# A change to a kernel

A Trainium2 kernel in raw Bass. Each change is traced through the code before it is run; then its result is given, and at the end why.

## The inputs

From the reference program:

~~~python
D_MODEL = 1024
BATCH = 1
SEQ = 512
DEPTH = 2
GRID_W = 64
CTX_LEN = 256
D_MIX = D_MODEL
D_RWKV = D_MIX // 4
RWKV_HEAD_DIM = 64
RWKV_HEADS = D_RWKV // RWKV_HEAD_DIM
DECAY_LORA = 64
ICL_LORA = 64
D_CONV = D_MIX // 4
CONV_WIDTH = 3
D_ATTN = D_MIX // 2
DIFF_HEAD_DIM = 64
DIFF_V_DIM = 2 * DIFF_HEAD_DIM
DIFF_HEADS = D_ATTN // DIFF_V_DIM
Q_BLOCK = 128
ROPE_THETA = 10000.0
ROPE_AXIS_DIM = DIFF_HEAD_DIM // 2
NORM_EPS = 1e-6
RWKV_GN_EPS = 64e-5
IN_SPLITS = (D_RWKV, D_RWKV, D_RWKV, DECAY_LORA, DECAY_LORA, ICL_LORA, ICL_LORA, D_RWKV,
             D_CONV, D_CONV, D_CONV, D_CONV,
             D_ATTN, D_ATTN, D_ATTN, D_ATTN)
D_IN = 4 * D_RWKV + 2 * DECAY_LORA + 2 * ICL_LORA + 4 * D_CONV + 4 * D_ATTN
CHUNK = 64
N_LEFT_CHUNKS = 8
BAND = (N_LEFT_CHUNKS + 1) * CHUNK
HEAD_DIM = 64
N_HEADS_A = 8
N_HEADS_B = 8
A_W = N_HEADS_A * HEAD_DIM
B_W = N_HEADS_B * HEAD_DIM
MIX_W = A_W + B_W
REL_CLIP = 256
LRU_WIDTH = D_MODEL
LRU_BLOCKS = 4
CONV_WIDTH_2 = 4
def setup_inputs(seed=0):
    out = dict(first_inputs(seed))
    for name, value in second_inputs(seed + 1).items():
        if name != "x":
            out[name + "_2"] = value
    return out
def setup_inputs(seed=0):
    import zlib
    import numpy as np
    out = dict(_drawn_inputs(seed))
    spreads = {}
    factors = {'rwkv_w_up': 5.761,
     'rwkv_ln_g': 3.906,
     'rwkv_ln_b': 30.235,
     'diff_subln_g': 2.734,
     'rg_b_a_2': 58.555,
     'rg_b_i_2': 27.394}
    for name, (base, spread) in spreads.items():
        noise = np.random.default_rng([zlib.crc32(name.encode()), seed]).standard_normal(out[name].shape)
        drawn = base * np.exp(spread * noise) if base else spread * noise
        out[name] = __import__('jax').numpy.asarray(drawn.astype(out[name].dtype))
    for name, factor in factors.items():
        out[name] = (out[name] * factor).astype(out[name].dtype)
    return out
~~~

## The kernel

This version passes the check below. Parts that the changes do not touch are left out, as marked.

~~~python
import itertools
import math
from contextlib import ExitStack
import numpy as np
import concourse.bass as bass
from concourse import mybir
ALU = mybir.AluOpType
ACT = mybir.ActivationFunctionType
AXX = mybir.AxisListType.X
F32 = mybir.dt.float32
F32R = mybir.dt.float32r
P = 128
D = 1024
NB = D // P
SEQ, CTX = 512, 256
TOK = SEQ + CTX
NT = TOK // P
DEPTH = 2
# ... lines 19 to 25 left out
C_CONV = 1280
# ... lines 27 to 32 left out
    at, out = start, {}
# ... lines 34 to 39 left out
def constant_columns():
    cols, parts = {}, []
    def put(name, a):
        cols[name] = (sum(p.shape[1] for p in parts), a.shape[1])
        parts.append(a.astype(np.float32))
# ... lines 45 to 52 left out
    for d in range(2):
        before = t[:, None] < s[None, :] if d == 0 else t[:, None] > s[None, :]
        put(f"seen{d}", np.concatenate([before, before | (t[:, None] == s[None, :])], 1))
    lev = []
    for j in range(6):
        for d in range(2):
            r, c = t[:, None] >> j, s[None, :] >> j
            same = (r >> 1) == (c >> 1)
            lev.append(same & ((r & 1) == 1) & ((c & 1) == 0) if d == 0 else same & ((r & 1) == 0) & ((c & 1) == 1))
# ... lines 62 to 74 left out
def build_program(nc, t, out):
    with ExitStack() as ctx:
# ... lines 77 to 86 left out
        hhi = place("hhi", [P, NB, TOK], F32R)
        hlo = place("hlo", [P, NB, TOK], F32R)
# ... lines 89 to 122 left out
        def S(name):
            if name not in sems:
                sems[name] = ctx.enter_context(nc.semaphore(name))
            return sems[name]
        totals = {}
        class Signal:
            def __init__(self, name, total):
                self.sem, self.base = S(name), totals.get(name, 0)
                totals[name] = self.base + total
            def at(self, n):
                return self.base + n
        SEGS = {TOK: [(0, 512), (512, TOK)], SEQ: [(0, 512)]}
        stages = []
        def add_stage(name, body, iters, ntok, rhs, outs):
            st = dict(name=name, body=body, iters=iters, ntok=ntok, rhs=rhs, outs=outs, U=len(body), no=len(outs))
            if stages:
                l = stages[-1]
                st["g0"], st["o0"] = l["g0"] + l["U"] * l["iters"], l["o0"] + l["no"] * l["iters"]
                l["next"] = body[0]
            else:
                st["g0"], st["o0"] = 0, 0
            st["next"] = None
            assert st["U"] % 2 == 0 and st["no"] % 2 == 0
            stages.append(st)
# ... lines 147 to 151 left out
        def turns(st):
            n, lo = st["iters"], 1 if st["g0"] == 0 or "ready" in st or "ramp" in st or "first" in st or "late" in st or "begun" in st else 0
# ... lines 154 to 168 left out
        def sp_stage(sp, st):
            def do(i, last):
                for u, (v, k0, kb, c0, cstep, o, first, fin) in enumerate(st["body"]):
                    g = i * st["U"] + (st["g0"] + u)
                    wait_pos(sp, S("w_split"), g - 1)
                    sp.dma_start(wraw[:, u % 2, 0:kb, :], v[:, k0:k0 + kb, bass.ds(i * cstep + c0, P)]) \
                        .then_inc(S(f"w_landed{u % 2}"), 16)
            run_turns(sp, st, do)
# ... lines 177 to 192 left out
        def split_and_evac(eng, which, part, st):
            def do(i, last):
                for u, desc in enumerate(st["body"]):
                    nxt = st["body"][(u + 1) % st["U"]]
                    if u == st["U"] - 1 and last:
                        nxt = st["next"]
                    if nxt is not None and not ("begun" in st and isinstance(i, int) and i == 0 and u == 0) and not ("ramp" in st and isinstance(i, int) and i == 0 and (u == 0 or "spare" in st)):
# ... lines 200 to 203 left out
                    if desc[7] and st["outs"][o][0] == which:
# ... lines 205 to 207 left out
                        if "begun" in st and isinstance(i, int) and i == 0:
# ... lines 209 to 216 left out
        def pe_ramp(pe, st, ramp, accs, rhs, n):
            pe.wait_ge(S("w_split"), st["g0"] + 2)
            for k in range(8):
                if k == 7:
                    ramp.pe_sum(pe, 7)
                pe.wait_ge(*ramp.ready(k))
# ... lines 223 to 232 left out
        def pe_stage(pe, st):
            def do(i, last):
# ... lines 235 to 238 left out
                for u, (v, k0, kb, c0, cstep, o, first, fin) in enumerate(st["body"]):
                    if "first" in st and isinstance(i, int) and i == 0 and u == 0:
                        st["first"](pe, st)
                        continue
                    if "begun" in st and isinstance(i, int) and i == 0:
                        st["begun"](pe, st, u)
# ... lines 245 to 249 left out
                    if first and not spare:
                        wait_pos(pe, S(f"evac_done{o % 2}"), i * (st["no"] // 2) + (st["o0"] // 2 + o // 2))
                    rhi, rlo = st["rhs"]
                    for s0, s1 in SEGS[st["ntok"]]:
                        acc = PW[o % 2][:, s0 + SEQ:s1 + SEQ] if spare else PW[o % 2][:, s0:s1]
                        for k in range(kb):
                            if "late" in st and isinstance(i, int) and i == 0 and (u, k) in st["late"]:
                                pe.wait_ge(*st["late"][u, k])
                            if "ready" in st and isinstance(i, int) and i == 0 and u == 0 and s0 == 0:
                                pe.wait_ge(*st["ready"](k))
                            a, b = first and k == 0, fin and k == kb - 1
                            pe.matmul(acc, wh[:, k, :], rhi[:, k0 + k, s0:s1], start=a, stop=False)
                            pe.matmul(acc, wl[:, k, :], rhi[:, k0 + k, s0:s1], start=False, stop=False)
                            last_mm = pe.matmul(acc, wh[:, k, :], rlo[:, k0 + k, s0:s1], start=False, stop=b)
                    last_mm.then_inc(S("w_used"), 1)
            run_turns(pe, st, do)
# ... lines 266 to 272 stand in the diff
                self.st = add_stage(name, self.body, 1, 0, rhs, [])
                self.segs = []
                for i, u in enumerate(units):
# ... lines 276 to 281 stand in the diff
                self.where = {(s[0], s[1]): i for i, s in enumerate(self.segs)}
            def chunks(self, u):
                return sum(u_["kb"] if s1 - s0 > 256 else u_["kb"] // 2 for u_ in [self.units[u]]
                           for s0, s1 in u_["segs"])
            def ks(self, i):
                u, j, s0, s1, last = self.segs[i]
                kb = self.units[u]["kb"]
                return [(k,) for k in range(kb)] if s1 - s0 > 256 else [(k, k + 1) for k in range(0, kb, 2)]
            def bank_of(self, i):
# ... lines 291 to 296 stand in the diff
                                                           else i // 2)),)
            def pe_ramp(self, e):
                rhi, rlo = self.rhs
                e.wait_ge(S("w_split"), self.st["g0"] + 2)
                for k in range(8):
                    e.wait_ge(*self.ready(k))
                    for i, (u, j, s0, s1, last) in enumerate(self.segs[:self.ramp]):
# ... lines 304 to 309 left out
                        elif k == 7:
                            ins.then_inc(self.full.sem, 1)
                    yield
                for _ in range(self.chunks(0) + self.chunks(1) - 8):
                    yield
            def evacuated(self, u, j=0):
                i = self.where[u, j]
                return self.free[i % 2].sem, self.free[i % 2].at(i // 2 + 1)
            def sp(self, sp):
                sp_stage(sp, self.st)
            def pe(self, e):
                rhi, rlo = self.rhs
                g0 = self.st["g0"]
                if self.ready:
                    yield from self.pe_ramp(e)
                for i, (u, j, s0, s1, last) in enumerate(self.segs):
                    if i < self.ramp:
                        continue
                    k0, kb = self.units[u]["k0"], self.units[u]["kb"]
                    acc = bank(i % 2)[:, 0:s1 - s0]
                    if j == 0:
                        e.wait_ge(S("w_split"), g0 + u + 1)
                    for wait in self.freed(i):
                        e.wait_ge(*wait)
                    for ks in self.ks(i):
                        for k in ks:
                            e.matmul(acc, whi[:, u % 2, k, :], rhi[:, k0 + k, s0:s1], start=k == 0, stop=False)
                            e.matmul(acc, wlo[:, u % 2, k, :], rhi[:, k0 + k, s0:s1], start=False, stop=False)
                            ins = e.matmul(acc, whi[:, u % 2, k, :], rlo[:, k0 + k, s0:s1], start=False, stop=k == kb - 1)
                        if ks[-1] == kb - 1:
                            if last:
                                ins.then_inc(S("w_used"), 1)
                            else:
                                ins.then_inc(self.full.sem, 1)
                        yield
            def after(self, u):
                if u + 1 < len(self.body):
                    return self.body[u + 1]
                return self.st["next"] if self.split_next else None
            def evac(self, a, i):
                u, j, s0, s1, last = self.segs[i]
                if last:
                    a.wait_ge(S("w_used"), self.st["g0"] + u + 1)
                else:
                    a.wait_ge(self.full.sem, self.full.at(self.full_before[i] + 1))
                self.units[u]["evac"](a, s0, s1, bank(self.bank_of(i))[:, 0:s1 - s0]).then_inc(self.free[i % 2].sem, 1)
            def act(self, a):
                for i, (u, j, s0, s1, last) in enumerate(self.segs):
                    for c in range(len(self.ks(i))):
                        if c == 0 and i:
                            self.evac(a, i - 1)
                        if c == 1 and j == 0 and not (self.ready and u == 0):
# ... lines 362 to 365 left out
                self.evac(a, len(self.segs) - 1)
                yield
            def dve(self, v):
                for i, (u, j, s0, s1, last) in enumerate(self.segs):
                    for c in range(len(self.ks(i))):
                        if c == 2 and j == 0 and not (self.ready and u == 0):
# ... lines 372 to 378 left out
        phases = []
        def phase(name, **engines):
            phases.append(engines)
# ... lines 382 to 418 left out
        def sp_rows(sp):
            def rows(i, at, ap, n):
                sp.dma_start(VR[at:at + n, i, :], ap).then_inc(S("vec_rows"), 16)
# ... lines 422 to 446 left out
            for l in range(DEPTH):
                sp.dma_start(lamb[:, l, :], t["diff_lambda"][l].rearrange("a b -> (a b)").unsqueeze(0)
                              .to_broadcast([P, 256])).then_inc(S("lam_rows"), 16)
        N_ROWS = 16 * (12 * DEPTH + 9)
        def sp_inputs(sp):
            for dst, src in ((const[:, 0:NEARLY], t["const"][:, 0:NEARLY]),
                             (crow[0:8, :], t["c"][0].rearrange("(k p) -> k p", p=P)),
                             (crow[8:16, :], t["c_ctx"].rearrange("(k p) -> k p", p=P))):
                sp.dma_start(dst, src).then_inc(S("first_inputs"), 16)
            for T in range(NT):
                src = t["x"][0, T * P:(T + 1) * P, :] if T < 4 else t["ctx"][0, (T - 4) * P:(T - 3) * P, :]
                sp.dma_start(xtok[:, T, :], src).then_inc(S(f"x_landed{T}"), 16)
            sp_rows(sp)
# ... lines 460 to 540 left out
        def dve_inputs(dve):
# ... lines 542 to 576 left out
            def low(b):
                dve.wait_ge(rooted.sem, rooted.at(b + 1))
                dve.tensor_tensor(hlo[:, b, :], htmp[:, b % 2, :], hhi[:, b, :].bitcast(F32), ALU.subtract) \
                   .then_inc(low_done.sem, 1)
            for b in range(NB):
                if b % 4 == 0:
                    dve_first_scales(dve, b // 4)
                for s, (s0, s1) in enumerate(SEGS[TOK]):
# ... lines 585 to 627 left out
        def act_inputs(act):
# ... lines 629 to 654 left out
            def rounded(b):
                act.wait_ge(S("h_scaled"), b + 1)
                act.activation(hhi[:, b, :], htmp[:, b % 2, :], ACT.Copy).then_inc(rooted.sem, 1)
# ... lines 658 to 676 left out
        def stream_phase(*sts, before=(), pe=None, dve=None, act=None):
            for what in ("ready", "first", "begun"):
                if before and what in before[-1]:
                    sts[0][what] = before[-1][what]
            def engine(which, stage, after):
                def run(e):
                    for part in before:
                        if which in part:
                            part[which](e)
                    for st in sts:
                        stage(e, st)
                    if after:
                        after(e)
                return run
            more = {"pool": lambda pool: [part["pool"](pool) for part in before if "pool" in part]} \
                if any("pool" in part for part in before) else {}
            phase(sts[0]["name"], sp=engine("sp", sp_stage, None), **more, pe=engine("pe", pe_stage, pe),
                  act=engine("act", lambda e, st: split_and_evac(e, "act", hi_part, st), act),
                  dve=engine("dve", lambda e, st: split_and_evac(e, "dve", lo_part, st), dve))
# ... lines 696 to 734 left out
        def post_norm(name, m, last, ntok, gcol):
            segs = SEGS[ntok]
# ... lines 737 to 742 left out
            def pe(e):
                for s0, s1 in segs:
                    ins = e.matmul(PW[2][:, s0:s1], ones, last[:, s0:s1], start=False, stop=True)
                ins.then_inc(summed.sem, 1)
                spin(e, 7, 24)
# ... lines 748 to 761 left out
        def pre_norm(name, ntok, gcol, shift, xnew=None, into=None):
            segs = SEGS[ntok]
            to_hi, to_lo = into or (hhi, hlo)
            ns = len(segs)
# ... lines 766 to 785 left out
            def pe(e):
                for b in range(NB):
                    e.wait_ge(made.sem, made.at(b + 1))
                    for s0, s1 in segs:
                        ins = e.matmul(PW[3][:, s0:s1], ones, sq[:, b % 2, s0:s1], start=b == 0, stop=b == NB - 1)
                    ins.then_inc(summed.sem, 1)
                spin(e, 5, 20)
# ... lines 793 to 810 left out
            return dict(pe=pe, act=act, dve=dve, ready=lambda k: (low_done.sem, low_done.at(k + 1)))
        class Ramp:
            def __init__(self, name, m, last, gpost, gpre, into):
                self.m, self.last, self.gpost, self.gpre, self.into = m, last, gpost, gpre, into
                spare = lambda j: xT[:, 2 * j:2 * j + 2, SEQ:TOK]
                self.root1, self.rstd, self.work = spare(0), spare(1), spare(2)
                self.sq = arena(f"sq_{name}", [P, 4, SEQ], off=57 * K1)
                self.tmp = arena(f"branch_{name}", [P, 2, SEQ], off=65 * K1)
                (self.summed1, self.rooted1, self.xnew, self.squared, self.summed,
                 self.rounded, self.low, self.rooted) = (Signal(n_, c) for n_, c in (
                     ("post_summed", 1), ("post_rooted", 1), ("post_x", NB), ("pre_squares", NB),
                     ("pre_summed", NB), ("pre_rounded", NB), ("pre_low", NB), ("pre_rooted", 1)))
            def ready(self, k):
# ... lines 824 to 826 left out
            def pe(self, e):
                e.matmul(PW[2][:, 0:SEQ], ones, self.last[:, 0:SEQ], start=False, stop=True).then_inc(self.summed1.sem, 1)
                spin(e, 7, 24)
# ... lines 830 to 873 left out
        def split_mix(ntok):
            hr, low_done = Signal("mix_rounded", NB), Signal("mix_low", NB)
            def act(a):
                for b in range(NB):
                    a.activation(hhi[:, b, 0:ntok], mix[:, b, 0:ntok], ACT.Copy).then_inc(hr.sem, 1)
# ... lines 879 to 883 left out
            return dict(act=act, dve=dve, ready=lambda k: (low_done.sem, low_done.at(k + 1)))
        def conv_mixer(l, full, before, late=None):
# ... lines 886 to 892 left out
            units = [dict(w=kview(t["w_in"][l]), k0=0, kb=8, col=C_CONV + P * j, segs=SEGS[n],
                          evac=put(j, ACT.Silu if j >= 6 else ACT.Copy)) for hp in range(2) for j in (2 + hp, 4 + hp, hp, 6 + hp)]
            dense = Dense(f"conv{l}", units, (hhi, hlo), ready=before[-1]["ready"])
            def evacuated(v, i):
                for j in range(len(units[i]["segs"])):
                    v.wait_ge(*dense.evacuated(i, j))
# ... lines 899 to 921 left out
            for i in range(8):
                for c in range(dense.chunks(i)):
                    order.append(("unit", i))
                    if i in (2, 6) and c == 3:
                        order.append(("conv", i // 4))
                    if i == 4 and c == 3:
                        order.append(("gated", 0))
                    if late and i and c == 2:
                        order.append(("turned", MFIRST + i - 1))
                    if late and c == 10:
                        order.append(("rows", MFIRST + i))
                    if late and i == 1 and c == 3:
                        order.append(("lambdas", 0))
            order.append(("unit", 8))
            if late:
                order.append(("turned", MFIRST + 7))
            order.append(("gated", 1))
            def pe_program(e):
                for part in before:
                    part["pe"](e)
                units_ = dense.pe(e)
                for name, i in order:
                    if name == "unit":
                        next(units_, None)
# ... lines 946 to 949 left out
            def act_program(a):
                for part in before:
                    part["act"](a)
                    if part is before[0] and not late:
                        hi_part(a, 0, dense.st, 1, dense.body[1])
                units_ = dense.act(a)
                for name, i in order:
                    if name == "unit":
                        next(units_, None)
                    elif name == "rows":
                        act_mod_rows(a, i)
            def dve_program(v):
                if not late:
                    lo_part(v, 0, dense.st, 1, dense.body[1])
                for part in before:
                    part["dve"](v)
                units_ = dense.dve(v)
                for name, i in order:
                    if name == "unit":
                        next(units_, None)
                    elif name == "conv":
                        dve_conv(v, i)
                    elif name == "gated":
# ... lines 973 to 978 left out
            def sp_program(sp):
                for part in before:
                    if "sp" in part:
                        part["sp"](sp)
                dense.sp(sp)
            phase(f"conv{l}", sp=sp_program, pe=pe_program, act=act_program, dve=dve_program,
                  **({"pool": pool_inputs} if late else {}))
        def attention(l, full):
            n = TOK if full else SEQ
            w = kview(t["w_in"][l])
            q, k, vch, vtok = (arena(f"a{n_}{l}", [P, 2, TOK], off=6 * j * K1) for j, n_ in enumerate("qkvt"))
# ... lines 990 to 998 left out
            HS = 6 if full else 4
            steps = [(h, qt) for h in range(4) for qt in range(HS)]
            ns = len(steps)
# ... lines 1002 to 1011 left out
            nf = 4 * (2 if full else 1)
            ns2 = 2 * ns - (8 if full else 0)
            sc_, mx, ex, cb_, tr, at, vt, vk, pv, osq, osum, ort, omix, roped = (
                Signal(f"attn_{nm}", c) for nm, c in (
                    ("scores", 2 * ns), ("max", 2 * ns), ("exps", 2 * ns), ("combined", ns), ("turned", ns2),
                    ("AT", ns2), ("vturn", 8), ("vtok", 8), ("out", nf), ("out_read", nf), ("sums", nf), ("root", nf),
                    ("normed", nf), ("roped", 8)))
            units = []
            for h in range(4):
                for j, (dest, c0, m) in enumerate(((q, C_AQ, n), (k, C_AK, TOK), (vch, C_AV, TOK))):
                    ev = ringed(dest, h, *((sc_, 2 * HS * (h - 1)), (sc_, 2 * HS * (h - 1)), (vt, 2 * (h - 1)))[j])
                    units.append(dict(w=w, k0=0, kb=8, col=c0 + P * h, segs=SEGS[m], evac=ev))
            for h in range(4):
                units.append(dict(w=w, k0=0, kb=8, col=C_AZ + P * h, segs=SEGS[n], evac=put(z, h)))
            dense = Dense(f"attn{l}", units, (hhi, hlo))
            def evacuated(e, u):
                for j in range(len(units[u]["segs"])):
                    e.wait_ge(*dense.evacuated(u, j))
            def final_of(h, is_ctx):
                return 2 * h + is_ctx if full else h
            def turns_before(i):
                return sum(1 if steps[x][1] >= 4 else 2 for x in range(i))
# ... lines 1034 to 1156 left out
            def dve_rope(v, h, which):
                x = (q, k)[which][:, h % 2, 0:SEQ]
                v.wait_ge(*dense.evacuated(3 * h + which))
# ... lines 1160 to 1166 left out
            def after_slot(s):
                h, x = s // HS, s % HS
                if full:
# ... lines 1170 to 1173 left out
            def real(job):
                return 0 <= job[1] < 4
            per_slot = [0] * (ns + 4)
            at_chunk = {}
            done = sum(dense.chunks(u) for u in range(3))
            lead = done
            for h in range(4):
                nxt = range(3 * (h + 1), 3 * (h + 2)) if h < 3 else range(12, 16)
                total = sum(dense.chunks(u) for u in nxt)
# ... lines 1183 to 1185 left out
            for u in range(12):
                if u % 3 < 2:
                    at_chunk[c + 9 if u else 9] = ("rope", u // 3, u % 3)
                c += dense.chunks(u)
            order, c = [], 0
            def chunks(m):
                nonlocal c
                for _ in range(m):
                    order.append(("unit", c, 0))
                    if c in at_chunk:
                        order.append(at_chunk[c])
                    c += 1
            chunks(lead - 3)
            order.append(("scores", 0, 0))
# ... lines 1200 to 1218 stand in the diff
                        if 1 <= i <= ns:
                            pe_turn(e, i - 1, name == "second")
                    elif name == "values":
                        pe_values(e, i, x)
# ... lines 1223 to 1226 left out
            def act_program(a):
                a.preload_act_table_set("natural_log_exp_and_others")
                units_ = dense.act(a)
                for name, i, x in order:
                    if name == "unit":
                        next(units_, None)
                    elif name == "first":
                        if 1 <= i <= ns:
                            act_at(a, i - 1, 0)
                        if i < ns:
                            act_exps(a, i)
                    elif name == "second":
                        if 1 <= i <= ns:
# ... lines 1240 to 1246 left out
            def dve_program(v):
                units_ = dense.dve(v)
                for name, i, x in order:
                    if name == "unit":
                        next(units_, None)
                    elif name == "rope":
                        dve_rope(v, i, x)
                    elif name == "scores":
                        dve_max(v, i)
                    elif name == "first":
                        if i < ns:
# ... lines 1258 to 1275 stand in the diff
            col = lambda name, i: VC[:, l, LROW[name] + i:LROW[name] + i + 1]
            r = arena(f"r{l}", [P, 2, TOK])
            k = arena(f"k{l}", [P, 2, TOK], off=6 * K1)
            v_ = arena(f"v{l}", [P, 2, TOK], off=12 * K1)
# ... lines 1280 to 1314 left out
            def put(dest, o, func=ACT.Copy):
                def ev(a, s0, s1, acc):
                    if dest is lora and o == 0 and s0 == 0:
                        a.wait_ge(*gates["done"])
                    return a.activation(dest[:, o, s0:s1], acc, func)
                return ev
# ... lines 1321 to 1327 stand in the diff
            def pe_up(e, kind, hp):
                if kind == 0 and hp == 0:
                    e.wait_ge(s_wup.sem, s_wup.at(32))
                if hp == 0:
                    evacuated(e, kind)
# ... lines 1333 to 1433 left out
            pe_jobs = {(1, 3): [(pe_up, 0, 0)], (1, 10): [(pe_up, 0, 1)], (2, 4): [(pe_up, 1, 0)], (2, 11): [(pe_up, 1, 1)],
# ... lines 1435 to 1437 left out
                       (9, dense.chunks(9) - 1): [(lambda e: pe_scores(e, 0, 0),)]}
            act_jobs = {(1, 6): [(act_sigmoids, 0, 0)], (2, 1): [(act_sigmoids, 0, 1)], (2, 7): [(act_sigmoids, 1, 0)],
                        (3, 2): [(act_sigmoids, 1, 1)], (5, 8): [(act_root,)], (9, 0): [(lambda a: act_first_decays(a),)]}
            dve_jobs = {(0, 0): [(dve_first,)], (1, 8): [(dve_scan_decays, 0)], (2, 6): [(dve_scan_decays, 1)],
                        (4, 3): [(dve_squares,)], (4, 10): [(dve_bound, 0)], (5, 5): [(dve_bound, 1)], (5, 11): [(dve_kk,)],
                        (6, 3): [(dve_vtok, 0), (dve_vtok, 1)], (6, 5): [(dve_vtok, 2)], (6, 6): [(dve_vtok, 3)],
# ... lines 1444 to 1463 stand in the diff
                keys_and_queries(pool, 0, 0)
                arena2_free(pool)
            def arena2_free(e):
                e.wait_ge(S("w_used"), dense.st["g0"] + len(stream_units))
# ... lines 1468 to 1476 left out
            def has_y(j):
                return full or j >= 2
# ... lines 1479 to 1482 left out
            mb, mk, unit, xt, ab_out, kw_out = (count(n_, m_) for n_, m_ in (
                ("mb", 2), ("mk", 2), ("unit", 1), ("xt", 1), ("ab_out", 2), ("kw_out", 2)))
            T_made, T_out, X_made, X_out = (count(n_, m_) for n_, m_ in (("T", 12), ("T_out", 12), ("X", 10), ("X_out", 10)))
            xa, xa_out, gq, G_out = (count(n_, m_) for n_, m_ in (("xa", 1), ("xa_out", 2), ("gq", 1), ("G_out", 1)))
            first_y = 0 if full else 2
# ... lines 1488 to 1522 left out
            def pe_p1(e, j, lv, d):
                if lv == 0:
                    wait(e, unit, 1, j, 1)
# ... lines 1526 to 1691 left out
            def act_first_decays(a):
                a.wait_ge(S("w_used"), dense.st["g0"] + len(stream_units) - 1)
# ... lines 1694 to 1762 left out
            def dve_unit(v, j):
                v.drain()
                L = MB[j % 2][:, :, 0, :]
                v.tensor_tensor(L, L, ident2.unsqueeze(1).to_broadcast([P, 8, CH]), ALU.add).then_inc(unit.sem, 1)
# ... lines 1767 to 1822 left out
            def slot(s):
# ... lines 1824 to 1831 left out
                for name, j, lv, d in (
# ... lines 1833 to 1839 left out
                        ("decayed", b, 1, 0), ("ab", a, 0, 0), ("p1", s, 5, 0), ("p1", s, 5, 1), ("unit", a, 0, 0),
# ... lines 1841 to 1852 left out
            program = [("Lk", 0, 0, 0), ("mask_b", 0, 0, 0), ("mask_b", 0, 1, 0), ("unit", 0, 0, 0), ("decays", 1, 0, 0),
# ... lines 1854 to 1873 left out
            def act_scan(a):
                arena2_free(a)
                a.preload_act_table_set("natural_log_exp_and_others")
                for name, j, lv, d in program:
# ... lines 1878 to 1893 left out
                    elif name == "w0":
                        if has_y(0):
                            wait(a, QT_out, 1, 0, 1)
                        hi_part(a, 0, dense.st, len(stream_units), dense.st["next"])
                    elif name == "high":
                        act_high(a, j)
            def dve_scan(v):
# ... lines 1901 to 1903 left out
                for name, j, lv, d in program:
# ... lines 1905 to 1912 left out
                    elif name == "unit":
# ... lines 1914 to 1922 left out
                    elif name == "w0":
                        lo_part(v, 0, dense.st, len(stream_units), dense.st["next"])
# ... lines 1925 to 1938 left out
            groups = [P, SEQ, None] if full else [P, None]
            NG = len(groups)
            sum_bank = [4, 5, 6] if full else [4, 6]
# ... lines 1942 to 2004 left out
            def act_high(a, b):
                if b == 7:
                    wait(a, QT_out, 1, LAST - first_y, 1)
                a.activation(hhi[:, b, 0:n], mix[:, b, 0:n], ACT.Copy).then_inc(rounded.sem, 1)
            def act_high_y(a, g):
                a.wait_ge(y_done.sem, y_done.at(g + 1))
                a.activation(of(hhi[:, 0:2, :], g), of(y, g), ACT.Copy).then_inc(rounded.sem, 1)
# ... lines 2012 to 2032 left out
            def dve_low(v, b):
                v.wait_ge(rounded.sem, rounded.at(b - 1))
                v.tensor_tensor(hlo[:, b, 0:n], mix[:, b, 0:n], hhi[:, b, 0:n].bitcast(F32), ALU.subtract).then_inc(low_done.sem, 1)
            def dve_low_y(v, g):
                v.wait_ge(rounded.sem, rounded.at(7 + g))
                v.tensor_tensor(of(hlo[:, 0:2, :], g), of(y, g), of(hhi[:, 0:2, :].bitcast(F32), g), ALU.subtract) \
# ... lines 2039 to 2078 left out
                    dve_read_y(v, g)
                for g in range(NG):
                    dve_low_y(v, g)
            def pool_program(g):
# ... lines 2083 to 2089 stand in the diff
                act_scan(a)
                act_tail(a)
            def dve_program(v):
                engine(v, dense.dve(v), dve_jobs, gates["dve"])
                dve_scan(v)
                dve_tail(v)
            part = dict(sp=dense.sp, pe=pe_program, act=act_program, dve=dve_program, pool=pool_program, first=pe_tail)
            return part
        phase_of = {}
        before = []
        in_arena = lambda name, shape, off: arena(name, shape, off=48 * K1 + off)
        for l in range(DEPTH):
            full = l < DEPTH - 1
            n = TOK if full else SEQ
            v = lambda kind, l=l: (lambda b, s: scl[:, 3 * l + kind, 2 * b + s:2 * b + s + 1])
            if l == 0:
                conv_mixer(l, full, [dict(sp=sp_inputs, pe=pe_inputs, act=act_inputs, dve=dve_inputs, ready=first_ready)],
# ... lines 2107 to 2119 stand in the diff
        def attn2(m, last, gpost):
            TR, STEPS, HALF = 8, 32, 3
            w = kview(t["attn_w_in_2"][0])
            h2 = (arena2("h2hi", [P, NB, SEQ], F32R), arena2("h2lo", [P, NB, SEQ], F32R, off=16 * K1))
            bias = arena2("bias2", [P, 8, SEQ], off=32 * K1)
            mhi = place("mix2hi", [P, NB, SEQ], F32R, at=at_mix)
            mlo = place("mix2lo", [P, NB, SEQ], F32R, at=at_mix + 16 * K1)
            q, k, vch, vtok = (arena(f"{n_}2", [P, 2, SEQ], off=(8 + 4 * j) * K1) for j, n_ in enumerate("qkvt"))
# ... lines 2128 to 2140 left out
            for tr in range(TR):
                for j in range(3):
                    o = 3 * tr + j
                    col = (1536 if tr % 2 == 0 else 0) + 512 * j + P * (tr // 2)
                    body.append((w, 0, 8, col, 0, o, True, True))
# ... lines 2146 to 2151 left out
                    outs.append(("dve", ev))
# ... lines 2153 to 2155 left out
            st["spare"] = [place(f"spare2_{x}", [P, 8, P], F32R, at=at_mix + 4 * K1 * i) for i, x in enumerate(("hi", "lo"))]
# ... lines 2157 to 2160 left out
            def pe_units(e):
                for half, _ in enumerate(pe_ramp(e, st, ramp, (bank(0), bank(1)), h2, SEQ)):
# ... lines 2163 to 2165 left out
                for u, (v, k0, kb, c0, cstep, o, first, fin) in enumerate(body):
# ... lines 2167 to 2181 left out
            def act_units(a):
                for u in range(nu):
                    for kk in range(8):
                        if kk == 1 and u >= 2:
                            hi_part(a, 0, st, u + 1, body[u + 1] if u + 1 < nu else st["next"])
                        yield
            def dve_units(v):
# ... lines 2189 to 2191 left out
                for u in range(nu):
                    for kk in range(8):
                        if kk == 0 and u:
                            evac(u - 1)
                        if kk == 2 and u >= 2:
                            lo_part(v, 0, st, u + 1, body[u + 1] if u + 1 < nu else st["next"])
# ... lines 2198 to 2337 left out
            def logs_before(i):
                return sum(kind(x) == "B" for x in range(i))
# ... lines 2340 to 2398 left out
            order = [("unit", 0)] * (24 - HALF) + [("slot", -1, 1)] + [("unit", 0)] * HALF
            for s in range(STEPS + 3):
                for half in range(2):
                    order.append(("slot", s, half))
                    if s < STEPS - 4:
                        order += [("unit", 0)] * HALF
                    elif s == STEPS - 4 and half == 0:
                        order.append(("unit", 0))
                    elif s == STEPS - 4:
                        order.append(("second", 0))
                    elif s < STEPS + 2:
                        n = 2 * (s - STEPS + 3) + half
                        if n < 7:
                            order.append(("begin", 0, n))
                        if 1 <= n < 8:
                            order.append(("begin", 1, n - 1))
            order += [("begin", 1, tr) for tr in range(TR - 1) if ("begin", 1, tr) not in order]
            order += [("begin", 0, tr) for tr in range(TR - 1) if ("begin", 0, tr) not in order]
            def merged(units, slot, second=None, begin=None):
# ... lines 2418 to 2431 left out
            def pe_program(e):
                ramp.pe(e)
                merged(pe_units, pe_slot, begin=pe_begin)(e)
            def act_program(a):
                ramp.act(a, st)
                merged(act_units, act_slot, split_second(hi_part))(a)
            def dve_program(v):
                ramp.dve(v, st)
                merged(dve_units, dve_slot, split_second(lo_part))(v)
            def sp_units(sp):
                for u, (v, k0, kb, c0, cstep, o, first, fin) in enumerate(body):
                    if u == 2:
                        sp.wait_ge(S("phase_end"), 3 * phase_of["attn2"])
                        sp.wait_ge(S("bias_stored"), 16)
                        src = bass.AP(fwdd.tensor, fwdd.offset, [[1, P], [LR, 8], [1, SEQ]])
                        sp.dma_start(bias[:, :, :], src).then_inc(S("bias_tile"), 16)
                    sp.wait_ge(S("w_split"), g0 + u - 1)
                    sp.dma_start(wraw[:, u % 2, 0:kb, :], v[:, k0:k0 + kb, c0:c0 + P]).then_inc(S(f"w_landed{u % 2}"), 16)
# ... lines 2450 to 2454 left out
        def ffn(l, m, last, gpost):
# ... lines 2456 to 2487 left out
            def pe_program(e):
                ramp.pe(e)
                pe_stage(e, st_gu)
            def act_program(a):
                ramp.act(a, st_gu)
                split_and_evac(a, "act", hi_part, st_gu)
            def dve_program(v):
# ... lines 2495 to 2508 left out
        def recurrent(m, last, gpost):
# ... lines 2510 to 2628 left out
            def gated(e, b):
# ... lines 2630 to 2660 left out
            def pe_program(e):
                ramp.pe(e)
                dense = pe_units(e)
# ... lines 2664 to 2668 left out
            def act_program(a):
                ramp.act(a, st)
                dense = act_units(a)
# ... lines 2672 to 2684 left out
            def dve_program(v):
                ramp.dve(v, st)
                dense = dve_units(v)
# ... lines 2688 to 2703 left out
            def pool_program(pool):
                pool.wait_ge(S("phase_end"), 3 * phase_of["rg"])
# ... lines 2706 to 2714 left out
        st, last, zero = squares_beside("b20", m0, in_arena, lambda ev: plain("wout2", t["attn_w_out_2"][0], 0, 8, SEQ,
                                                                               mixed, ev))
        stream_phase(st, before=[attn_part, dict(zero, begun=attn_begun)])
# ... lines 2718 to 2720 left out
        st, last, zero = squares_beside("b21", m1, in_arena, lambda ev: plain("wout3", t["rg_w_out_2"][0], 0, 8, SEQ,
                                                                               mixed, ev))
        stream_phase(st, before=[rg_part, dict(zero, ready=rg_ready)])
# ... lines 2724 to 2762 left out
        def sp_out(sp):
            done = [(T, 0, o_rows, T + 1) for T in range(4)] + [(0, 512, o_rows, 5), (1, 512, o_rows2, 1), (2, 512, o_rows, 6),
                                                              (3, 512, o_rows2, 2)]
            for T, c, sig, count in done:
                sp.wait_ge(sig.sem, sig.at(count))
                sp.dma_start(out[0, T * P:(T + 1) * P, c:c + 512], otok[:, T, c:c + 512]).then_inc(S("out_stored"), 16)
            sp.wait_ge(S("out_stored"), 128)
        phase("output", sp=sp_out, pe=pe_out, act=act_out, dve=dve_out)
        def run(eng, which):
            for i, ph in enumerate(phases):
                if which in ph:
                    ph[which](eng)
                eng.drain().then_inc(S("phase_end"), 1)
                eng.wait_ge(S("phase_end"), 3 * (i + 1))
# ... lines 2777 to 2817 left out
~~~

## The check

Each version is built for the chip and then run in the instruction-level simulator with its race detector on. The run must end, and the outputs must be finite and agree with the reference within bounds. A version can fail by a data race, a semaphore race, a deadlock, NaN or inf, wrong values, a read of memory that it has not written, or a refusal by the build. The simulator fills memory that was never written with NaN and refuses most reads of bytes that still belong to an earlier tile. The race detector takes semaphore waits and drains, with what follows from them, as order. Queue order serves between TensorE's matmuls and transposes, except in the row-tile case below; on another engine it does not order a compute instruction's write after an earlier compute instruction's read, whatever the distance. It also counts as data races, when nothing orders them, two engines on one PSUM bank and 32-partition quadrant, reads included; two matmuls from different row tiles of one tiling mode into one bank and quadrant; and two Pool instructions in which different Q7 cores both read or both write the same 16 partitions, the cores being counted from each operand's start partition. A wait on an engine's compute instruction covers its earlier compute instructions. Most reads of SBUF or PSUM bytes last written under another tensor's name are refused, padding included.

## Change 1, to the kernel above

~~~diff
--- before.py
+++ after.py
@@ -266,7 +266,7 @@
             if "after_pe" in st:
                 st["after_pe"](pe)
         class Dense:
-            def __init__(self, name, units, rhs, ready=None, split_next=True):
+            def __init__(self, name, units, rhs, ready=None, split_next=True, banks_of=None):
                 self.units, self.rhs, self.ready, self.split_next = units, rhs, ready, split_next
                 self.ramp = sum(len(u["segs"]) for u in units[:2]) if ready else 0
                 self.body = [(u["w"], u["k0"], u["kb"], u["col"], 0, i, True, True) for i, u in enumerate(units)]
@@ -276,6 +276,8 @@
                     for j, (s0, s1) in enumerate(u["segs"]):
                         self.segs.append((i, j, s0, s1, j == len(u["segs"]) - 1))
                 n = len(self.segs)
+                self.taken = [(f.sem, f.at((len(banks_of.segs) + 1 - b) // 2)) for b, f in enumerate(banks_of.free)] \
+                    if banks_of else []
                 self.full = Signal("seg_full", sum(not s[4] for s in self.segs))
                 self.free = [Signal(f"seg_free{b}", (n + 1 - b) // 2) for b in range(2)]
                 self.full_before = [sum(not s[4] for s in self.segs[:i]) for i in range(n)]
@@ -291,6 +293,8 @@
                 return i if i < self.ramp else i % 2
             def freed(self, i):
                 b = i % 2
+                if i < 2 and self.taken:
+                    return (self.taken[b],)
                 if i < self.ramp or i < 2:
                     return ()
                 return ((self.free[b].sem, self.free[b].at(max(i // 2 - 1, 1) if i < self.ramp + 2 and self.ramp > 2
@@ -1200,19 +1204,26 @@
             chunks(3)
             for s in range(ns + 4):
                 order.append(("first", s, 0))
+                if s == ns:
+                    order.append(("unit", c, 0))
+                order += [("stream", 0, 0)] * 2 if s == ns else []
                 order += [job for job in after_slot(s) if real(job)][:1]
                 chunks(per_slot[s] // 2)
                 order.append(("second", s, 0))
+                order += [("stream", 0, 0)] * 2 if ns <= s < ns + 2 else []
                 if s + 1 < ns:
                     order.append(("scores", s + 1, 0))
                 order += [job for job in after_slot(s) if real(job)][1:]
                 chunks(per_slot[s] - per_slot[s] // 2)
-            order.append(("unit", c, 0))
+            stream_begun = {}
             def pe_program(e):
                 units_ = dense.pe(e)
+                stream_begun["units"] = stream_begun["dense"].pe(e)
                 for name, i, x in order:
                     if name == "unit":
                         next(units_, None)
+                    elif name == "stream":
+                        next(stream_begun["units"])
                     elif name == "scores":
                         pe_scores(e, i)
                     elif name in ("first", "second"):
@@ -1258,18 +1269,20 @@
                             dve_combine(v, i)
                     elif name == "sums":
                         dve_normed(v, i, x)
-            phase("attention", sp=dense.sp, pe=pe_program, act=act_program, dve=dve_program)
+            attn_part = dict(sp=dense.sp, pe=pe_program, act=act_program, dve=dve_program)
             silu, gated = Signal("attn_silu", 4), Signal("attn_gated", 1)
             def act_gate(a):
                 for h in range(4):
                     evacuated(a, 12 + h)
                     a.activation(z[:, h, 0:n], z[:, h, 0:n], ACT.Silu).then_inc(silu.sem, 1)
             def dve_gate(v):
+                v.drain()
                 for h in range(4):
                     v.wait_ge(silu.sem, silu.at(h + 1))
                     v.tensor_tensor(mix[:, 4 + h, 0:n], mix[:, 4 + h, 0:n], z[:, h, 0:n], ALU.mult)
                 v.drain().then_inc(gated.sem, 1)
-            return dict(act=act_gate, dve=dve_gate, done=(gated.sem, gated.at(1)))
+            stream_begun["chunks"] = sum(job[0] == "stream" for job in order)
+            return attn_part, dict(act=act_gate, dve=dve_gate, done=(gated.sem, gated.at(1)), dense=dense, begun=stream_begun)
         def rwkv(l, full, gates):
             n = TOK if full else SEQ
             w_in = t["w_in"][l]
@@ -1321,7 +1334,8 @@
             stream_units = [dict(w=w_in_k, k0=0, kb=8, col=c0 + P * o, segs=SEGS[m], evac=put(dest, o, func if o == 0 or dest is z else ACT.Copy))
                      for dest, c0, m, func in ((lora, C_LORA, TOK, ACT.Tanh), (k, C_K, TOK, ACT.Copy), (v_, C_V, TOK, ACT.Copy),
                                                (r, C_R, n, ACT.Copy), (z, C_Z, n, ACT.Silu)) for o in range(2)]
-            dense = Dense(f"rwkv{l}", stream_units, (hhi, hlo), split_next=False)
+            dense = Dense(f"rwkv{l}", stream_units, (hhi, hlo), split_next=False, banks_of=gates["dense"])
+            gates["begun"]["dense"] = dense
             def evacuated(e, u):
                 for j in range(len(stream_units[u]["segs"])):
                     e.wait_ge(*dense.evacuated(u, j))
@@ -1444,20 +1458,20 @@
                         (6, 7): [(dve_vtok, 4), (dve_vtok, 5), (dve_keys, 0)], (7, 3): [(dve_keys, 1)],
                         (7, 5): [(dve_rated, 0)], (7, 7): [(dve_rated, 1)], (8, 3): [(dve_bonus,)],
                         (9, 3): [(lambda v: keys_and_queries(v, 0, 1),)], (9, 6): [(dve_bonus_v,)]}
-            def engine(e, units_, jobs, first=None):
+            def engine(e, units_, jobs, first=None, begun=0):
                 if first:
                     first(e)
                 for u in range(len(stream_units)):
                     for c in range(dense.chunks(u)):
-                        next(units_, None)
+                        if u or c >= begun:
+                            next(units_, None)
                         for what, *args in jobs.get((u, c), ()):
                             what(e, *args)
                 next(units_, None)
             def pool_weights(pool):
-                pool.wait_ge(S("phase_end"), 3 * phase_of[f"rwkv{l}"])
+                pool.wait_ge(*gates["done"])
                 pool.dma_start(wup[:, 0, :], t["rwkv_w_up"][l].rearrange("d a n -> (d a) n")).then_inc(s_wup.sem, 16)
                 pool.dma_start(wup[:, 1, :], t["rwkv_a_up"][l].rearrange("d a n -> (d a) n")).then_inc(s_wup.sem, 16)
-            phase_of[f"rwkv{l}"] = len(phases)
             def pool_stream(pool):
                 pool_weights(pool)
                 pool.wait_ge(s_bonus.sem, s_bonus.at(1))
@@ -2083,7 +2097,7 @@
                 pool_stream(g)
                 pool_scan(g)
             def pe_program(e):
-                engine(e, dense.pe(e), pe_jobs)
+                engine(e, gates["begun"]["units"], pe_jobs, begun=gates["begun"]["chunks"])
                 pe_scan(e)
             def act_program(a):
                 engine(a, dense.act(a), act_jobs, gates["act"])
@@ -2107,13 +2121,13 @@
                            late=True)
             else:
                 conv_mixer(l, full, before + [pre_norm(f"{l}", TOK, v(0), v(1), before[0]["xnew"])])
-            gates = attention(l, full)
+            attn_part, gates = attention(l, full)
             rwkv_part = rwkv(l, full, gates)
             m = arena(f"m{l}", [P, NB, TOK], off=24 * K1)
             st, last, zero = squares_beside(f"{l}", m, in_arena,
                                              lambda ev: plain(f"wout{l}", t["w_out"][l], 0, 8, n, (hhi, hlo), ev))
             rwkv_part["zero"] = zero["dve"]
-            stream_phase(st, before=[rwkv_part])
+            stream_phase(st, before=[attn_part, rwkv_part])
             if full:
                 before = [post_norm(f"{l}", m, last, n, v(2))]
         b2 = lambda name, base=0: (lambda b: VC[:, 2, B2ROW[name] + base + b:B2ROW[name] + base + b + 1])
~~~

### Trace

1. The hunks in order.
   - `Dense.__init__` gains `banks_of`.
   - `self.taken` becomes a pair of (`seg_free0/1`, count) waits taken from another Dense.
   - `freed(i)` returns `taken[b]` for i of 0 or 1.
   - Attention's `order` moves its last "unit" from the very end to slot `ns`, and adds "stream" jobs that run rwkv's PE generator (PSUM bank 0, `whi/wlo[:,0]`, `hhi/hlo`).
   - Attention is no longer a phase of its own, and returns `attn_part` beside `gates`. `dve_gate` begins with a drain.
   - rwkv's Dense gets `banks_of=gates["dense"]`.
   - `engine` skips the first `begun` chunks.
   - `pool_weights` waits on `gates["done"]` instead of `phase_end`, and the `phase_of` entry goes.
   - `stream_phase` gets `[attn_part, rwkv_part]`.

2. Counts in `taken`. With `full`, attention has 16 units of two segments, so n = 32: bank 0 gives (32+1-0)//2 = 16 and bank 1 gives (32+1-1)//2 = 16. Without `full`, each head gives 1+2+2 segments and each z unit 1: 20+4 = 24, so 12 and 12. `free[b]` holds totals of the same formula, and `evac` adds 1 to `free[i % 2]`. The waits therefore mean every attention segment of that bank is evacuated. For i = 2 of rwkv, `ramp` is 0, so `freed` gives `free[0].at(1)`, the evacuation of rwkv's segment 0. The counts agree.

3. Number of stream jobs. At s = `ns`, two come after "first" and two after "second"; at s = `ns`+1, two more: six. rwkv unit 0 (lora, `SEGS[TOK]`) has 8 chunks for (0,512) and 4 for (512,768), so 12. The six cover k = 0..5 of segment 0. No `full` or `w_used` increment falls in them, because that needs `ks[-1] == kb - 1`. `engine` then skips c = 0..5 of u = 0 and continues the same generator from c = 6. The printed PE jobs start at (1,3). `stream_begun["units"]` is set in the PE emission of attention, which `stream_phase` runs before rwkv's `pe`. Other engines meet "stream" in if/elif chains whose printed branches do not name it.

4. Is attention's Dense finished before the first stream chunk? The loop puts `chunks(per_slot[s])` in slots; heads 0..3 fill the slots up to `ns`-1, though the filling lines 1183-1185 are left out. The extra `unit` at s = `ns` then ends the PE generator and makes ACT emit its final `evac`. That evac waits on `w_used` of the last attention unit, already issued on PE.

5. Could the PE block in the stream? Its first chunk waits on `w_split` at g0+1 and `taken[0]`. The split of rwkv's unit 0 comes from `after(u)`, which returns `self.st["next"]` at attention's last unit, at c = 1 on ACT and c = 2 on DVE. SP's load needs only `w_split` g-1. Bank 0's last attention segment (30 or 22) is evacuated at the following segment's c = 0. All of this precedes slot `ns` in every queue. Segment 1 needs `taken[1]`, the final evac, which ACT now issues in slot `ns`. Had that evac stayed at the end it would still have preceded rwkv. No cycle appears: ACT's rwkv evac waits on `gated`, `gated` on DVE and `silu`, and those on attention's own PE jobs, issued before PE's remaining rwkv chunks.

6. PSUM. Stream matmuls write `bank(0)`. Its readers were attention's evacs, closed by `taken[0]`. Whether an attention tail job uses bank 0 stands in left-out lines; nothing printed places one there. The partial group in bank 0 stays open across other attention matmuls. The Trainium skill's PSUM page says a `first_mm` clears bits for its own 2 KiB bank only, so matmuls in other banks leave it alone.

7. The lost phase barrier, ACT side. What does ACT write first in rwkv? `act_gate` writes z in place after `evacuated(a, 12 + h)`, a wait on the write of z. Then `hi_part` for unit 1 writes weights, guarded as between other units. The first write to rwkv's own arena buffers is `put` of lora with o = 0 and s0 = 0, which has `a.wait_ge(*gates["done"])`. k, v_, r and z come later on ACT. So attention's q, k, v buffers are not overwritten early.

8. What does `gated` cover? DVE drains, waits for `silu` 4, multiplies, drains and increments. The drain covers all attention DVE work. `silu` 4 covers ACT's earlier compute instructions, since a wait on an engine's compute instruction covers its earlier compute instructions. PE's attention results are read by ACT or DVE, whose waits carry PE's order. Every consumer behind `gated` is therefore behind attention.

9. DVE side. `mix[:, 4 + h]` is written by DVE in attention and read by `dve_gate`. The Trainium skill's VectorE page warns that its pipeline flush does not make a same-engine read-after-write safe, and here the removed barrier is replaced by the explicit `v.drain()`. `dve_first` at (0,0) follows the second drain.

10. PE's first non-dense rwkv job, `pe_up` (0,0), writes other banks that attention used. It has `e.wait_ge(s_wup.sem, s_wup.at(32))`. Those 32 come from Pool's two DMAs, which now follow `gates["done"]`, so attention's readers of those banks are behind it. `evacuated(e, kind)` adds lora's evac, itself after `gated`.

11. Pool. `wup`'s bytes were formerly safe after the `phase_end` count; `gated` covers the same ACT and DVE work and the PE work they consumed. `attn_gated` has one increment per layer, by DVE, so no other increment can meet the wait. Dropping one phase per layer changes `len(phases)`, but `phase_of` entries such as "attn2" are taken from that list, and `run` uses the enumerated i.

12. Operand reads. `hhi/hlo` were the rhs of attention's Dense too, and their next writes are in the scan, behind `arena2_free`'s wait for all rwkv `w_used`. `before[-1]` is `rwkv_part`, which has only `first`; the dictionary key `begun` lives in `gates`, so `stream_phase` does not take it for a stage hook.

13. Weighing. No certain fault stands. The riskiest access is rwkv's matmul into bank 0 while attention still runs, closed by `self.taken`; next come rwkv's arena writes without the barrier, closed by `a.wait_ge(*gates["done"])` and `v.drain()`. What remains is a possible conflict in unprinted attention tail jobs. The forecast is a pass.

Verdict before the run: it passes the check (chance of passing: 83 in 100).

### Result

The version passed the check. It also gave the right result on a Trainium2 chip.

## Why change 1 passed

A near version failed with a data race:

~~~text
RaceCondition: Single-core race (core 0)
READ(mix_60) without proper synchronization with prior op WRITE(mix_60) which is DVE instruction #386, but this READ is only synchronized with DVE instructions through #385.
[cut]
~~~

From that version to this one:

~~~diff
--- before.py
+++ after.py
@@ -1277,4 +1277,5 @@
                     a.activation(z[:, h, 0:n], z[:, h, 0:n], ACT.Silu).then_inc(silu.sem, 1)
             def dve_gate(v):
+                v.drain()
                 for h in range(4):
                     v.wait_ge(silu.sem, silu.at(h + 1))
~~~

With attention no longer its own phase, the `drain` and `phase_end` wait in `run` no longer stand between attention's last DVE work and `dve_gate`. Its multiply `v.tensor_tensor(mix[:, 4 + h, 0:n], mix[:, 4 + h, 0:n], z[:, h, 0:n], ALU.mult)` reads `mix` that DVE itself last wrote in attention. The `v.wait_ge(silu.sem, silu.at(h + 1))` before it orders ScalarE's `z` and what ScalarE had itself waited for, which did not include this last write, and the `v.drain()` after the loop comes too late for that read.

The added `v.drain()` at the head of `dve_gate` closes it. The near version differs by that line alone, and its message says a READ of `mix_60` is synchronized with DVE only through #385 while the WRITE is DVE #386. The message does not print the reader; it is one of the multiplies in `dve_gate`, the only reads between the added drain and the one already after the loop. The rule comes from the check's statement that waits and drains count as order, and the VectorE page says the pipeline flush after each op does not make a same-engine read-after-write safe. In the earlier kernel the phase-end drain and wait protected this read.

The other risk, streaming rwkv's matmuls into `bank(0)` while attention runs, is held by `return (self.taken[b],)`, whose counts equal all of attention's evacuations of that bank.

The trace in hindsight. Step 9 decided it: it named the `mix` read in `dve_gate`, the removed barrier and the explicit `v.drain()`, which is the pair the near version's message points to. Recounted, the numbers hold: 16 and 16 or 12 and 12 evacuations, 12 chunks in lora's unit and six stream jobs.

One step is unsupported, though not shown to be false. Step 10 says `pe_up` "writes other banks that attention used"; the printed lines of `pe_up` show only its waits, so its banks are not printed.

Steps 4 to 6 rested on left-out lines: the slot filling, and which banks attention's tail jobs use. The pass settles, for the simulator, the doubt left in step 13 about those jobs. The chip run gave the right result separately.

To carry over. When a phase boundary is removed between two pieces of code, look for each engine's reads of what it wrote itself just before, and check that a drain or a wait stands between them, since a wait on another engine's semaphore need not cover them.
